# A change to a kernel

A Trainium2 kernel in raw Bass. Each change is traced through the code before it is run; then its result is given, and at the end why.

## The inputs

From the reference program:

~~~python
D_MODEL = 1024
BATCH = 1
SEQ = 256
DEPTH = 4
N_MIXERS = 3
N_A = (DEPTH + 2) // 3
N_B = (DEPTH + 1) // 3
N_C = DEPTH // 3
CONV_WIDTH = 3
RET_HEADS = 4
RET_DK = D_MODEL // RET_HEADS
RET_DV = 2 * RET_DK
RET_VDIM = RET_HEADS * RET_DV
RET_CHUNK = 128
ROPE_BASE = 10000.0
SGU_HALF = 3 * D_MODEL
SGU_GROUPS = 4
SGU_GD = SGU_HALF // SGU_GROUPS
SGU_CHUNK = 128
N_EXPERTS = 16
N_GROUPS = 4
EXPERTS_PER_GROUP = N_EXPERTS // N_GROUPS
TOP_K = 2
D_EXPERT = D_MODEL // 2
PLE_DIM = 256
ALPHA = (2 * DEPTH) ** 0.25
BETA = (8 * DEPTH) ** -0.25
LN_EPS = 1e-5
kernel_name = "hybrid_conv_retention_sgu_moe_deepnorm"
_drawn_inputs = setup_inputs
def setup_inputs(seed: int = 0) -> dict:
    key = jax.random.key(seed)
    ks = jax.random.split(key, 24)
    def nrm(k, shape, scale):
        return jax.random.normal(k, shape, jnp.float32) * scale
    return {
        "x": nrm(ks[0], (BATCH, SEQ, D_MODEL), 1.0),
        "p": nrm(ks[1], (DEPTH, BATCH, SEQ, PLE_DIM), 1.0),
        "a_w_in": nrm(ks[2], (N_A, D_MODEL, 3 * D_MODEL), D_MODEL ** -0.5),
        "a_conv_w": nrm(ks[3], (N_A, CONV_WIDTH, D_MODEL), CONV_WIDTH ** -0.5),
        "a_w_out": nrm(ks[4], (N_A, D_MODEL, D_MODEL), D_MODEL ** -0.5 * BETA),
        "b_w_in": nrm(ks[5], (N_B, D_MODEL, 2 * D_MODEL + 2 * RET_VDIM), D_MODEL ** -0.5),
        "b_w_out": nrm(ks[6], (N_B, RET_VDIM, D_MODEL), RET_VDIM ** -0.5 * BETA),
        "c_w_in": nrm(ks[7], (N_C, D_MODEL, 2 * SGU_HALF), D_MODEL ** -0.5),
        "c_ln_g": 1.0 + nrm(ks[8], (N_C, SGU_HALF), 0.02),
        "c_ln_b": nrm(ks[9], (N_C, SGU_HALF), 0.02),
        "c_w_s": nrm(ks[10], (N_C, SGU_GROUPS, SGU_CHUNK, SGU_CHUNK), 0.5 * SGU_CHUNK ** -0.5),
        "c_b_s": 1.0 + nrm(ks[11], (N_C, SGU_GROUPS, SGU_CHUNK), 0.1),
        "c_w_out": nrm(ks[12], (N_C, SGU_HALF, D_MODEL), SGU_HALF ** -0.5 * BETA),
        "router_w": nrm(ks[13], (D_MODEL, N_EXPERTS), D_MODEL ** -0.5),
        "router_b": nrm(ks[14], (N_EXPERTS,), 0.01),
        "moe_w_gate": nrm(ks[15], (DEPTH, N_EXPERTS, D_MODEL, D_EXPERT), D_MODEL ** -0.5),
        "moe_w_up": nrm(ks[16], (DEPTH, N_EXPERTS, D_MODEL, D_EXPERT), D_MODEL ** -0.5),
        "moe_w_down": nrm(ks[17], (DEPTH, N_EXPERTS, D_EXPERT, D_MODEL), D_EXPERT ** -0.5 * BETA),
        "ln_g": 1.0 + nrm(ks[18], (DEPTH, 2, D_MODEL), 0.02),
        "ln_b": nrm(ks[19], (DEPTH, 2, D_MODEL), 0.02),
        "ple_w_proj": nrm(ks[20], (DEPTH, PLE_DIM, D_MODEL), PLE_DIM ** -0.5),
        "ple_w_gate": nrm(ks[21], (DEPTH, D_MODEL, D_MODEL), D_MODEL ** -0.5),
        "ple_b_gate": nrm(ks[22], (DEPTH, D_MODEL), 0.02),
    }
def setup_inputs(seed=0):
    import zlib
    import numpy as np
    out = dict(_drawn_inputs(seed))
    spreads = {}
    factors = {'c_ln_g': 26.394, 'c_ln_b': 22.346, 'ple_b_gate': 3.499}
    for name, (base, spread) in spreads.items():
        noise = np.random.default_rng([zlib.crc32(name.encode()), seed]).standard_normal(out[name].shape)
        drawn = base * np.exp(spread * noise) if base else spread * noise
        out[name] = __import__('jax').numpy.asarray(drawn.astype(out[name].dtype))
    for name, factor in factors.items():
        out[name] = (out[name] * factor).astype(out[name].dtype)
    return out
~~~

## The kernel

This version passes the check below. Parts that the changes do not touch are left out, as marked.

~~~python
import numpy as np
import concourse.bass as bass
from concourse import mybir
from contextlib import ExitStack
P = 128
D = 1024
SEQ = 256
T = SEQ // P
DEPTH = 4
KD = D // P
NB = 512
HEADS, DK, DV = 4, 256, 512
# ... lines 13 to 16 left out
NE, NG = 16, 4
FE = D // 2
PLE = 256
ALPHA = float((2 * DEPTH) ** 0.25)
# ... lines 21 to 25 left out
PAIRS = NE // 2
# ... lines 27 to 31 left out
def slot_starts():
    at, out = 0, []
    for layer in range(DEPTH):
# ... lines 35 to 51 left out
    earlier = [m for m in range(n) if place_of[m] == place_of[n] and m not in skipped]
# ... lines 53 to 57 left out
def expert_stream():
    out = []
    for p in range(PAIRS):
        down = [[(p - 1, "down", 2 * c + a) for a in range(2)] for c in range(2)] if p else [[], []]
        gate, up = [[[(p, part, i)] for i in range(4)] for part in ("gate", "up")]
# ... lines 63 to 68 left out
STREAM = expert_stream()
# ... lines 70 to 76 left out
def expert_places():
    starts, out = slot_starts(), []
    for layer in range(DEPTH):
# ... lines 80 to 124 left out
def lay_out(A):
# ... lines 126 to 131 left out
    for layer in range(DEPTH):
# ... lines 133 to 143 left out
    out["const"] = np.concatenate([fixed, A["router_w"].reshape(KD, P, NE).transpose(1, 0, 2).reshape(P, -1),
                                   np.broadcast_to(A["router_b"], (P, NE)), conv, A["c_b_s"][0].T], 1)
# ... lines 146 to 150 left out
def build(nc, A, out):
# ... lines 152 to 159 left out
    with ctx:
# ... lines 161 to 194 left out
        widths = [P, P, P, HALF, 16, KD * NE, NE, 6 * KD, SGROUPS]
        ends = [sum(widths[:i + 1]) for i in range(len(widths))]
        parts = [const[:, e - w:e] for e, w in zip(ends, widths)]
        ident, before, causal, slot_no, lower, rw, rb, conv_w, sgu_b = parts
# ... lines 199 to 207 left out
        score = sb("score", T, NE)
        sel = sb("sel", T, NE)
# ... lines 210 to 213 left out
        chosen = sb("chosen", T, NE)
        cw = sb("cw", T, NE)
        den = sb("den", T)
        comb = sb("comb", T, NE)
        key = sb("key", T, NE)
        big = sb("big", NE)
# ... lines 220 to 223 left out
        psum = ctx.enter_context(nc.psum_tensor("psum", [P, 8, NB], F))
# ... lines 225 to 249 left out
        pick = view(EX, T * NE * HALF, "p (t n) -> p t n", of=work_r, t=T)
# ... lines 251 to 288 left out
        weights_used = sem("weights_used")
# ... lines 290 to 292 left out
        x_half_ready, x_tile_ready, half_done = sem("x_half_ready"), sem("x_tile_ready"), sem("half_done")
# ... lines 294 to 297 left out
        dve_step = sem("dve_step")
# ... lines 299 to 302 left out
        chosen_ready, rank_in_psum = sem("chosen_ready"), sem("rank_in_psum")
        flag_ready, pick_ready = sem("flag_ready"), sem("pick_ready")
# ... lines 305 to 312 left out
        proj_in_psum = [sem(f"proj_in_psum{i}") for i in range(DEPTH)]
        proj_ready = [sem(f"proj_ready{i}") for i in range(DEPTH)]
        z_ready = {i: sem(f"z_ready{i}") for i in range(0, DEPTH, 3)}
        mt_in_psum = [sem(f"mixT_in_psum{i}") for i in range(DEPTH)]
        mt_ready = [sem(f"mixT_ready{i}") for i in range(DEPTH)]
        conv_ready = {i: sem(f"conv_ready{i}") for i in range(0, DEPTH, 3)}
        conv_hi = {i: sem(f"conv_hi{i}") for i in range(0, DEPTH, 3)}
        gT_ready = {i: sem(f"gT_ready{i}") for i in range(0, DEPTH, 3)}
        tap_ready = {i: sem(f"tap_ready{i}") for i in range(0, DEPTH, 3)}
        pad_ready = {i: sem(f"pad_ready{i}") for i in range(0, DEPTH, 3)}
# ... lines 323 to 331 left out
        over = [{n: sem(f"over_{n}{i}") for n in ("full", "pick", "tensor", "scalar", "vector")} for i in range(DEPTH)]
# ... lines 333 to 357 left out
        def wait_block(eng, L, b, t, tile0):
            if t == 0:
                eng.wait_ge(tile0, b + 1)
            else:
                eng.wait_ge(weights_used, starts[L][0] + 2 * (b + 1))
        def wait_rows(eng, L, t, tile0, count, end):
            if t == 0:
                eng.wait_ge(tile0, count)
            else:
                eng.wait_ge(weights_used, end)
# ... lines 368 to 375 left out
        def quads(bank, n=4):
            return psum[:, bank, :].rearrange("p (j n) -> p j n", j=n)
        @block.sync
        def _(sp):
            def load(n):
                at, m = RAW_OF[n], dense_before(n, RAW_OF)
                between = [L for L in range(DEPTH) if m is not None and m < starts[L][2] <= n]
                if between:
                    sp.wait_ge(experts_used, last_use(between[-1], ("raw", at)))
                elif m is not None:
                    sp.wait_ge(weights_used, m + 1)
# ... lines 387 to 389 left out
            def wait_place(L, k):
# ... lines 391 to 395 left out
                elif kind == "raw":
                    sp.wait_ge(weights_used, max(m for m in range(n + 1) if RAW_OF[m] == i) + 1)
                elif kind == "high":
                    sp.wait_ge(weights_used, max(m for m in range(n) if HIGH_OF[m] == i) + 1)
                elif kind == "bias":
                    sp.wait_ge(x_tile_ready, 6 * L)
# ... lines 402 to 404 left out
                elif kind == "norm":
                    sp.wait_ge(x_tile_ready, 6 * L + 2)
                elif kind == "x":
                    sp.wait_ge(x_lo_ready, T * (L + 1))
                elif kind == "xg":
                    sp.wait_ge(weights_used, starts[L][0] + MIXER_SLOTS[L % 3][0])
                elif kind == "y":
                    sp.wait_ge(weights_used, n)
                elif kind == "emb":
                    sp.wait_ge(weights_used, n + 1)
                elif L % 3 == 0 and i < 3:
                    sp.wait_ge(mt_in_psum[L], (4, 4, 8)[i])
                elif L % 3 == 0:
                    sp.wait_ge(conv_ready[L], 1)
                elif L % 3 == 1 and i >= 2:
                    sp.wait_ge(o_in_psum, 8)
                elif L % 3 == 2 and i < 3:
                    sp.wait_ge(mt_in_psum[L], 4 * (i + 1))
                elif L % 3 == 1 and i == 1:
                    sp.wait_ge(weights_used, n)
                else:
                    sp.wait_ge(weights_used, starts[L][0] + 28)
            def load_expert(L, k):
                p, part, i = STREAM[k]
                wait_place(L, k)
                sp.dma_start(expert_slot(L, k), A["experts"][L, p, ROW[part] + i]
                             ).then_inc(expert_full[places[L][k]], 16)
            sp.dma_start(ident, A["const"][:, 0:P]).then_inc(s_ident, 16)
            load_x(0)
            for L in range(DEPTH):
                n_mixer, n_proj, n_gate = starts[L]
                early = iter(load_order[L])
                for n in range(n_mixer + (2 if L else 0), n_gate):
                    load(n)
                    for _ in range(BEHIND[L % 3].get(n - n_mixer, 0)):
                        load_expert(L, next(early))
                    if n == QUICK - 1:
                        load_x(1)
                    if n == 5:
                        sp.dma_start(const[:, P:], A["const"][:, P:]).then_inc(s_const, 16)
                for k in early:
                    load_expert(L, k)
                for n in range(n_gate, n_gate + (6 if L + 1 < DEPTH else 4)):
                    load(n)
                sp.wait_ge(flag_ready, L + 1)
                crowded = sp.value_load(flag[0:1, 0:1], min_val=0, max_val=NE)
                with sp.If(crowded > 0):
                    o = over[L]
                    sp.wait_ge(experts_used, EXPERT_SLOTS * (L + 1))
                    def load_four(p, b):
                        sp.dma_start(w_over, A["experts"][L, p, 4 * b:4 * b + 4].rearrange("s q n -> q s n")
                                     ).then_inc(o["full"], 16)
                    def load_rest(r, p):
                        wait_over(sp, L, "tensor", "gate", r, p)
                        load_four(p, 1)
                        wait_over(sp, L, "tensor", "up", r, p)
                        load_four(p, 2)
                    load_four(0, 0)
                    for r in range(ROUNDS):
                        with sp.Fori(0, PAIRS - 1) as p:
                            load_rest(r, p)
                            wait_over(sp, L, "tensor", "down", r, p)
                            load_four(p + 1, 0)
                        load_rest(r, PAIRS - 1)
                        if r + 1 < ROUNDS:
                            wait_over(sp, L, "tensor", "down", r, PAIRS - 1)
                            load_four(0, 0)
            for t in range(T):
                for c, ready in enumerate((x_half_ready, x_tile_ready)):
                    cols = slice(c * NB, (c + 1) * NB)
                    sp.wait_ge(ready, 2 * (3 * DEPTH - 1) + t + 1)
                    sp.dma_start(out[0, t * P:(t + 1) * P, cols], x[:, t, cols]).then_inc(s_out, 16)
            sp.wait_ge(s_out, 16 * 2 * T)
        @block.gpsimd
        def _(pool):
            nc.gpsimd.memset(ones[:, :], 1.0).then_inc(s_ones, 1)
            pool.wait_ge(slot_full[RAW_OF[1]], 16)
            pool.dma_start(p_in, A["p"][0, 0].rearrange("(t p) d -> p t d", p=P)).then_inc(p_loaded, 16)
            rows = [0]
            def spread(tile, ready, count):
                nc.gpsimd.partition_broadcast(tile, tile[0:1]).then_inc(ready, count)
            def load_norm(L, i):
                for a, name in enumerate(("ln_g", "ln_b")):
                    pool.dma_start(ln_par[0:1, a, :], A[name][L, i].unsqueeze(0)).then_inc(norm_row, 16)
                rows[0] += 32
                pool.wait_ge(norm_row, rows[0])
                spread(ln_par[:, :, :].rearrange("p a n -> p (a n)"), lnp_loaded, 32)
            pool.wait_ge(weights_used, 4)
            load_norm(0, 0)
            for L in range(DEPTH):
                if L % 3 == 2:
                    pool.wait_ge(x_tile_ready, 6 * L - 1)
                    pool.dma_start(sgu_w, A["c_w_s"][0].rearrange("g t s -> t g s")).then_inc(sw_loaded, 16)
                if L:
                    pool.wait_ge(x_tile_ready, 6 * L)
                    pool.dma_start(p_in, A["p"][L, 0].rearrange("(t p) d -> p t d", p=P)).then_inc(p_loaded, 16)
                if L % 3 == 1:
                    pool.dma_start(rot, A["rotary"]).then_inc(b_loaded, 16)
                    pool.dma_start(decay, A["decay"]).then_inc(b_loaded, 16)
                if L % 3 == 2:
                    for a, name in enumerate(("c_ln_g", "c_ln_b")):
                        pool.dma_start(c_ln[0:1, a, :], A[name][0].unsqueeze(0)).then_inc(gate_norm_row, 16)
                    pool.wait_ge(gate_norm_row, 32)
                    spread(c_ln[:, :, :].rearrange("p a n -> p (a n)"), c_loaded, 32)
                pool.wait_ge(experts_used, last_use(L, ("norm", 0)))
                load_norm(L, 1)
                pool.wait_ge(experts_used, last_use(L, ("bias", 0)))
                pool.dma_start(bgate[0:1, :], A["ple_b_gate"][L].unsqueeze(0)).then_inc(bias_row, 16)
                pool.wait_ge(bias_row, 16 * (L + 1))
                spread(bgate[:, :], bg_loaded, 16)
                if L + 1 < DEPTH:
                    pool.wait_ge(x_tile_ready, 6 * L + 4)
                    load_norm(L + 1, 0)
        @block.tensor
        def _(pe):
            mm = nc.tensor.matmul
            def quarters(n):
                return (w_hi[:, HIGH_OF[n], :].rearrange("p (j n) -> p j n", j=4),
                        w_lo[:, RAW_OF[n], :].rearrange("p (j n) -> p j n", j=4))
            def slot(n):
                pe.wait_ge(lo_ready, split_count(n))
                return quarters(n)
            def product(out, lhs, rhs, start, stop):
                mm(out, lhs[0], rhs[0], start=start, stop=False)
                mm(out, lhs[0], rhs[1], start=False, stop=False)
                return mm(out, lhs[1], rhs[0], start=False, stop=stop)
            def part(v, *at):
                return [a[at] for a in v]
            ALL = slice(None)
            def transpose4(bank, chunks):
                for i, c in enumerate(chunks):
                    last = nc.tensor.transpose(psum[:, bank, i * P:(i + 1) * P], c, ident[:, :])
                return last
            def keep_running(n, bank):
                for _ in range(n):
                    mm(psum[:, bank, :], constant[:, 0:P], constant[:, P:P + NB], start=True, stop=True)
            def transpose_tile(k, t):
                for q in range(2):
                    if k == 0:
                        pe.wait_ge(s_x[t], 16)
                    else:
                        pe.wait_ge((x_half_ready, x_tile_ready)[q], 2 * (k - 1) + t + 1)
                    transpose4(4 + 2 * t + q, [x[:, t, (4 * q + i) * P:(4 * q + i + 1) * P] for i in range(4)]
                               ).then_inc(xt_in_psum, 1)
            def keep_warm(n):
                for _ in range(n):
                    mm(psum[:, 7, 0:2 * P], warm[:, 0:P], warm[:, :], start=True, stop=True)
            def turned_tile(k, t):
                pe.wait_ge(xt_ready, low_parts(k, t, 1))
            def turned_quad(k, t, q):
                if q < whole_quads(k, t):
                    pe.wait_ge(xt_hi, 4 * k + 2 * t + q + 1)
                else:
                    pe.wait_ge(xt_ready, low_parts(k, t, q))
            def turn_p(L):
                pe.wait_ge(p_loaded, 16 * (L + 1))
                for t in range(T):
                    for j in range(2):
                        last = nc.tensor.transpose(psum[:, 3, j * SEQ + t * P:j * SEQ + (t + 1) * P],
                                                   p_in[:, t, j * P:(j + 1) * P], ident[:, :])
                last.then_inc(pt_in_psum, 1)
            def project_slot(L, q, t, i):
                n = starts[L][0] + 4 * q + i
                c, half = divmod(i, 2)
                if half == 0 and q:
                    pe.wait_ge(proj_ready[L], block_ready(q - 1, t, c))
                    if L % 3 == 1 and q == 5:
                        pe.wait_ge(g_ready, 2 * c + t + 1)
                w = quarters(n) if n < QUICK else slot(n)
                for j in range(4):
                    if n < QUICK and t == 0:
                        pe.wait_ge(quarter_lo, 4 * n + j + 1)
                    last = product(psum[:, 2 * t + c, :], part(xT, ALL, 4 * half + j, bass.ts(t, P)),
                                   part(w, ALL, j), half == 0 and j == 0, half == 1 and j == 3)
                if t == 1:
                    last.then_inc(weights_used, 1)
                elif half == 1:
                    last.then_inc(proj_in_psum[L], 1)
            def project_half(L, q, c):
                for i in range(2 * c, 2 * c + 2):
                    for t in range(T):
                        project_slot(L, q, t, i)
            def first_group(L):
                turned_tile(3 * L, 0)
                for i in range(4):
                    if i == 3:
                        transpose_tile(3 * L, 1)
                        if L % 3 == 2:
                            pe.wait_ge(sw_masked, 1)
                            transpose4(3, [sgu_w[:, g, :] for g in range(SGROUPS)]).then_inc(sw_in_psum, 1)
                    project_slot(L, 0, 0, i)
                turned_tile(3 * L, 1)
                if L % 3 == 2:
                    pe.wait_ge(sw_ready, 1)
                for i in range(4):
                    if i == 2:
# ... lines 601 to 604 left out
            def rows_slot(n, count, lhs, q, t, i, done):
# ... lines 606 to 610 left out
                for j, c in order:
                    last = product(psum[:, 2 * t + c, :], part(lhs, ALL, 2 * s + j, t),
                                   part(w, ALL, 2 * j + c), s == 0 and j == 0, s == count - 1 and j == 1)
                    if s == count - 1 and (j, c) == (1, 0) and done is not emb_in_psum:
                        last.then_inc(half_done, 1)
                if t == 1:
                    last.then_inc(weights_used, 1)
# ... lines 618 to 630 left out
            def gate_slot(L, t, i):
# ... lines 632 to 644 left out
                for j, c in order:
# ... lines 646 to 648 left out
                    else:
                        last = product(bank, part(xv, ALL, 2 * at + j, bass.ts(t, P)), part(w, ALL, 2 * j + c), start, stop)
                    if i == 3 and (j, c) == (1, 0):
                        last.then_inc(half_done, 1)
                if t:
                    last.then_inc(weights_used, 1)
# ... lines 655 to 805 left out
            def route(L):
                k = 3 * L + 1
                n_emb = starts[L][1]
                def logits(t):
                    for j in range(KD):
                        if j % 4 == 0:
                            pe.wait_ge(xt_hi, 4 * k + 2 * t + j // 4 + 1)
                        last = mm(psum[:, 4, t * NE:(t + 1) * NE], x_whole[:, j, t * P:(t + 1) * P], rw[:, j, :],
                                  start=j == 0, stop=j == KD - 1)
                    return last
                def embed(t, i):
# ... lines 817 to 819 left out
                    if i == 3:
                        last.then_inc(*((weights_used, 1) if t else (emb_in_psum, 1)))
# ... lines 822 to 836 left out
                mm(psum[:, 5, 0:T * NE], before[:, :], every, start=True, stop=False)
                mm(psum[:, 5, NE:2 * NE], ones[:, :], chosen[:, 0, :], start=False, stop=True
                   ).then_inc(rank_in_psum, 1)
                mm(psum[:, 4, 0:NE], ones[:, :], chosen[:, 0, :], start=True, stop=False)
                mm(psum[:, 4, 0:NE], ones[:, :], chosen[:, 1, :], start=False, stop=True
# ... lines 842 to 846 left out
            def columns(e):
                return slice(e * HALF, (e + 1) * HALF)
            def gather(Q, i, bank):
                for j in range(2):
                    chunk = slice((2 * i + j) * P, (2 * i + j + 1) * P)
# ... lines 852 to 869 left out
            def experts(L):
# ... lines 871 to 874 left out
                def wide(p, part, bank, s):
                    w = take(p, part, s)
# ... lines 877 to 917 left out
                pe.wait_ge(pick_ready, 2 * T * L + T)
# ... lines 919 to 927 left out
                crowded = pe.value_load(flag[0:1, 0:1], min_val=0, max_val=NE)
                pe.wait_ge(pick_ready, 2 * T * (L + 1))
# ... lines 930 to 1030 left out
            for L in range(DEPTH):
# ... lines 1032 to 1044 left out
                for i in range(4):
                    if i == 3 and L + 1 < DEPTH:
# ... lines 1047 to 1049 left out
        def _(act):
# ... lines 1051 to 1055 left out
            def split_slot(n):
                act.wait_ge(slot_full[RAW_OF[n]], raw_arrivals(n))
                for L in range(DEPTH):
# ... lines 1059 to 1061 left out
                if split_after(n) > 0:
                    act.wait_ge(weights_used, split_after(n))
                if n < QUICK:
                    for j in range(4):
                        cols = slice(j * NB, (j + 1) * NB)
# ... lines 1067 to 1100 left out
            def conv_mixer(L):
# ... lines 1102 to 1121 left out
                def save_gT(q):
                    for t in range(T):
                        act.wait_ge(conv_ready[L], 2 * q + t + 1)
                        at = (slice(None), slice(4 * q, 4 * q + 4), bass.ts(t, P))
# ... lines 1126 to 1208 left out
            def split_x(L, t):
                act.wait_ge(weights_used, starts[L][1])
                act.wait_ge(x_tile_ready, 6 * L + t + 1)
# ... lines 1212 to 1216 left out
            def route(L):
                act.wait_ge(logits_done, L + 1)
                copy(score[:, :, :], psum[:, 4, 0:T * NE].rearrange("p (t e) -> p t e", t=T), ACT.Sigmoid
                     ).then_inc(score_ready, 1)
            def experts(L):
# ... lines 1222 to 1255 left out
                stop[0] = starts[L + 1][2] if L + 1 < DEPTH else n_gate + 4
# ... lines 1257 to 1259 left out
                crowded = act.value_load(flag[0:1, 0:1], min_val=0, max_val=NE)
# ... lines 1261 to 1276 left out
            for L in range(DEPTH):
# ... lines 1278 to 1293 left out
                for t in range(T):
                    if t:
                        split_behind(starts[L][2] + 2)
                        if L + 1 < DEPTH:
                            save_tile(3 * L + 3, 0)
                        split_behind(starts[L][2] + 3)
                    for c in range(2):
                        cols = slice(c * NB, (c + 1) * NB)
# ... lines 1302 to 1304 left out
        def _(dve):
# ... lines 1306 to 1326 left out
            def split_slot(n):
                if n < QUICK:
                    for j in range(4):
                        cols = slice(j * NB, (j + 1) * NB)
# ... lines 1331 to 1334 left out
                for L in range(DEPTH):
# ... lines 1336 to 1344 left out
            def save_tile(k, t):
                for q in range(whole_quads(k, t), 2):
                    dve.wait_ge(xt_hi, 4 * k + 2 * t + q + 1)
                    at = (slice(None), slice(4 * q, 4 * q + 4), bass.ts(t, P))
# ... lines 1349 to 1378 left out
            def layer_norm(t, k, banks_read=None):
# ... lines 1380 to 1385 left out
                def subtract_mean(i):
                    cols = slice(i * NB, (i + 1) * NB)
# ... lines 1388 to 1391 left out
                for c, ready in enumerate((x_half_ready, x_tile_ready)):
                    cols = slice(c * NB, (c + 1) * NB)
                    stt(x[:, t, cols], x[:, t, cols], rstd, ln_par[:, 1, cols], ALU.mult, ALU.add).then_inc(ready, 1)
            def conv_mixer(L):
# ... lines 1396 to 1421 left out
                def weigh_quad(k):
                    q, t = divmod(k, 2)
                    at = (slice(None), slice(4 * q, 4 * q + 4), bass.ts(t, P))
                    dve.wait_ge(mt_in_psum[L], 4 + k + 1)
                    tt(bT[at], quad(4 + 2 * t + q), conv[at], ALU.mult).then_inc(conv_ready[L], 1)
                def save_quad(k):
                    q, t = divmod(k, 2)
                    at = (slice(None), slice(4 * q, 4 * q + 4), bass.ts(t, P))
# ... lines 1430 to 1449 left out
            def retention_mixer(L):
# ... lines 1451 to 1469 left out
                def save_rest(k):
                    h, c = divmod(k, 2)
                    dve.wait_ge(oT_hi, k + 1)
                    at = (slice(None), slice(4 * h, 4 * h + 4), bass.ts(c, P))
# ... lines 1474 to 1517 left out
            def sgu_mixer(L):
# ... lines 1519 to 1535 left out
                        v, (g, shift) = sv[:, t, 4 * b:4 * b + 4, :], [tiles(c_ln[:, a, b * NB:(b + 1) * NB]) for a in range(2)]
                        link(stt(v, v, mean, g, ALU.subtract, ALU.mult))
                        stt(v, v, rstd, shift, ALU.mult, ALU.add).then_inc(v_ready, 1)
                        if b % 2:
                            split_behind(n + 13 + 3 * t + b // 2)
                for used in range(19, 21):
                    split_behind(n + used)
                def gate(m):
                    for k in range(4 * m, 4 * m + 4):
                        b, c = divmod(k, 2)
                        us = su[:, c, 3 * b:3 * b + 3, :]
                        dve.wait_ge(vs_in_psum, k + 1)
                        stt(us, tiles(psum[:, 4 + k % 4, 0:SVB]), sgu_b[:, b // 2:b // 2 + 1], us, ALU.add, ALU.mult
                            ).then_inc(uv_ready, 1)
                def save_uvT(m):
                    for k in range(4 * m, 4 * m + 4):
                        s, t = divmod(k, 2)
                        dve.wait_ge(uv_hi, k + 1)
                        at = (slice(None), slice(4 * s, 4 * s + 4), t)
                        rest(uvT[1][at], quad(4 + k % 4), uvT[0][at]).then_inc(mt_ready[L], 1)
                dve.wait_ge(v_ready, 12)
                dve.wait_ge(proj_ready[L], 20)
                gate(0)
                split_behind(n + 21)
                gate(1)
                split_behind(n + 22)
                split_behind(n + 23)
                save_uvT(0)
                split_behind(n + 24)
                dve.wait_ge(proj_ready[L], 24)
                for q in range(2):
                    split_behind(n + 24 + 4 * q + 1)
                    split_behind(n + 24 + 4 * q + 2)
                    gate(q + 2)
                    split_behind(n + 24 + 4 * q + 3)
                    save_uvT(q + 1)
                    split_behind(n + 24 + 4 * q + 4)
            def split_x(L, t):
                dve.wait_ge(x_hi_ready, T * L + t + 1)
                rest(x_split[1][:, t, :], x[:, t, :], x_split[0][:, t, :]).then_inc(x_lo_ready, 1)
            def route(L):
                TG = T * NG
                low = lower.rearrange("p (i j) -> p i j", i=4)
                dve.wait_ge(score_ready, L + 1)
                link(tt(sel[:, :, :], score[:, :, :], rb.unsqueeze(1).broadcast_to([P, T, NE]), ALU.add))
                def after(count):
                    dve.wait_ge(dve_step, count)
                def compare(v, n, cmp):
                    other = v.unsqueeze(2).broadcast_to([P, n, 4, 4])
                    own = v.unsqueeze(3).broadcast_to([P, n, 4, 4])
                    step(tt(cmp[:, :, :, 4:8], other, own, ALU.is_equal))
                    step(tt(cmp[:, :, :, 0:4], other, own, ALU.is_gt))
                def break_ties(n, cmp):
                    step(tt(cmp[:, :, :, 4:8], cmp[:, :, :, 4:8], low.unsqueeze(1).broadcast_to([P, n, 4, 4]), ALU.mult))
                s8 = sel[:, :, :].rearrange("p t (g e) -> p (t g) e", g=NG)
                halves = s8.rearrange("p r (a b) -> p r a b", b=2)
                step(tt(sums[:, :, 0:4].rearrange("p r (i j) -> p r i j", i=2), s8[:, :, 0:2].unsqueeze(3).broadcast_to([P, TG, 2, 2]),
                        s8[:, :, 2:4].unsqueeze(2).broadcast_to([P, TG, 2, 2]), ALU.add))
                step(tt(sums[:, :, 4:6], halves[:, :, :, 0], halves[:, :, :, 1], ALU.add))
                compare(s8, TG, cmp1)
                after(steps[0] - 2)
                step(nc.vector.tensor_reduce(gscore[:, :, :].rearrange("p t g -> p (t g)"), sums[:, :, :], X, ALU.max))
                after(steps[0] - 1)
                break_ties(TG, cmp1)
                after(steps[0] - 1)
                compare(gscore[:, :, :], T, cmp2)
                after(steps[0] - 1)
                break_ties(T, cmp2)
                step(nc.vector.tensor_reduce(cnt[:, :], cmp1[:, :, :, :], X, ALU.add))
                after(steps[0] - 1)
                step(nc.vector.tensor_reduce(gcnt[:, :, :], cmp2[:, :, :, :], X, ALU.add))
                after(steps[0] - 1)
                step(ts(best[:, :, :], cnt[:, :, :], 1.5, None, ALU.is_lt))
                after(steps[0])
                stt(chosen[:, :, :].rearrange("p t (g e) -> p (t g) e", g=NG),
                    gcnt[:, :, :].rearrange("p t g -> p (t g)").unsqueeze(2).broadcast_to([P, TG, 4]), 0.5, best[:, :, :],
                    ALU.is_lt, ALU.mult).then_inc(chosen_ready, 1)
                dve.wait_ge(chosen_ready, L + 1)
                step(tt(cw[:, :, :], score[:, :, :], chosen[:, :, :], ALU.mult))
                split_x(L, 1)
                dve.wait_ge(rank_in_psum, 2 * L + 1)
                link(stt(key[:, :, :], psum[:, 5, 0:T * NE].rearrange("p (t e) -> p t e", t=T), 1.0,
                         chosen[:, :, :], ALU.add, ALU.mult))
                dve.wait_ge(rank_in_psum, 2 * (L + 1))
                step(ts(big[:, :], psum[:, 4, 0:NE], HALF + 0.5, None, ALU.is_gt))
                for part in (slice(0, 4), slice(4, NE)):
                    for t in range(T):
                        choose(t, part).then_inc(pick_ready, 1)
                link(nc.vector.tensor_reduce(den[:, :], cw[:, :, :], X, ALU.add))
                link(nc.vector.tensor_reduce(bigmax[:, :], big[:, :], X, ALU.max))
                nc.vector.tensor_copy(flag[:, :], bigmax[:, :]).then_inc(flag_ready, 1)
                link(nc.vector.reciprocal(den[:, :], den[:, :]))
                link(stt(comb[:, :, :], cw[:, :, :], 1 / ALPHA, den[:, :].unsqueeze(2).broadcast_to([P, T, NE]),
                         ALU.mult, ALU.mult))
                split_behind(starts[L][1] - 1)
            def choose(t, part):
                n = part.stop - part.start
                return tt(pick[:, t, part.start * HALF:part.stop * HALF].rearrange("p (e s) -> p e s", e=n),
                          slot_no.unsqueeze(1).broadcast_to([P, n, HALF]),
                          key[:, t, part].unsqueeze(2).broadcast_to([P, n, HALF]), ALU.is_equal)
            def weigh(of_pair, weight):
                return tt(pw[:, :, :].rearrange("p t (e s) -> p t e s", e=2),
                          of_pair.bitcast(F).rearrange("p t (e s) -> p t e s", e=2),
                          weight.unsqueeze(3).broadcast_to([P, T, 2, HALF]), ALU.mult)
            def experts(L):
                n_gate = starts[L][2]
                def save_y(p, c, bank):
                    dve.wait_ge(y_hi, 2 * (PAIRS * L + p) + c + 1)
                    cols = slice(c * NB, (c + 1) * NB)
                    high, low = outputs(L, p)
                    rest(low[:, cols], psum[:, bank, :], high[:, cols]).then_inc(y_ready, 1)
                def weigh_pair(p):
                    if p:
                        dve.wait_ge(place_in_psum, PAIRS * L + p)
                    else:
                        dve.wait_ge(pick_ready, 2 * T * (L + 1))
                    weigh(pick[:, :, p * P:(p + 1) * P], comb[:, :, 2 * p:2 * p + 2]).then_inc(pw_ready, 1)
                def silu(p):
                    dve.wait_ge(sig_ready, PAIRS * L + p + 1)
                    tt(hid, hid, psum[:, 4, :], ALU.mult).then_inc(silu_ready, 1)
                def save_place(p):
                    dve.wait_ge(place_in_psum, PAIRS * L + p + 1)
                    nc.vector.tensor_reduce(cg[:, p:p + 1], psum[:, 6, 0:SEQ], X, ALU.add).then_inc(cg_ready, 1)
                    if p == 2:
                        dve.wait_ge(put_done, 3 * L + 1)
                    elif p > 5:
                        dve.wait_ge(put_done, 3 * (L + 1))
                    ts(place_of(p), psum[:, 6, 0:SEQ], 0.0, None, ALU.is_gt).then_inc(place_ready, 1)
                def hidden(p):
                    dve.wait_ge(silu_ready, PAIRS * L + p + 1)
                    dve.wait_ge(cg_ready, PAIRS * L + p + 1)
                    dve.wait_ge(experts_used, expert_done(L, p, "up", 3))
                    stt(hid, psum[:, 5, :], cg[:, p:p + 1], hid, ALU.mult, ALU.mult).then_inc(h_ready, 1)
                weigh_pair(0)
                silu(0)
                for p in range(PAIRS - 1):
                    save_place(p)
                    weigh_pair(p + 1)
                    if p:
                        silu(p)
                        save_y(p - 1, 0, 6)
                        save_y(p - 1, 1, 6)
                    hidden(p)
                save_place(PAIRS - 1)
                silu(PAIRS - 1)
                save_y(PAIRS - 2, 0, 6)
                hidden(PAIRS - 1)
                save_y(PAIRS - 2, 1, 6)
                stop[0] = starts[L + 1][2] if L + 1 < DEPTH else n_gate + 4
                save_y(PAIRS - 1, 0, 4)
                save_y(PAIRS - 1, 1, 7)
                dve.wait_ge(put_half, L + 1)
                row_stats(0, 0)
                dve.wait_ge(flag_ready, L + 1)
                crowded = dve.value_load(flag[0:1, 0:1], min_val=0, max_val=NE)
                with dve.If(crowded > 0):
                    o = over[L]
                    dve.wait_ge(ffn_done, T * (L + 1))
                    rows = [(x[:, t, c * NB:(c + 1) * NB], psum[:, 2 * t + c, :]) for t in range(T) for c in range(2)]
                    for of_x, bank in rows:
                        nc.vector.tensor_copy(of_x, bank).then_inc(o["pick"], 1)
                    dve.wait_ge(o["pick"], 2 * T)
                    for r in range(ROUNDS):
                        i = PAIRS * r
                        if r:
                            dve.wait_ge(o["tensor"], len(OVER["tensor"]) * PAIRS * r)
                        ts(key[:, :, :], key[:, :, :], float(-HALF), None, ALU.add).then_inc(o["pick"], 1)
                        dve.wait_ge(o["pick"], 2 * T + (T + 1) * r + 1)
                        for t in range(T):
                            choose(t, slice(0, NE)).then_inc(o["pick"], 1)
                        dve.wait_ge(o["pick"], 2 * T + (T + 1) * (r + 1))
                        with dve.Fori(0, PAIRS) as p:
# ... lines 1708 to 1718 left out
                            for c in range(2):
                                cols = slice(c * NB, (c + 1) * NB)
# ... lines 1721 to 1735 left out
            for L in range(DEPTH):
# ... lines 1737 to 1766 left out
                for t in range(T):
                    if t and L + 1 < DEPTH:
                        save_tile(3 * L + 3, 0)
                        split_behind(n_gate + 2)
                    for c in range(2):
                        cols = slice(c * NB, (c + 1) * NB)
# ... lines 1773 to 1779 left out
                    for c, ready in enumerate((x_half_ready, x_tile_ready)):
                        cols = slice(c * NB, (c + 1) * NB)
# ... lines 1782 to 1800 left out
~~~

## The check

Each version is built for the chip and then run in the instruction-level simulator with its race detector on. The run must end, and the outputs must be finite and agree with the reference within bounds. A version can fail by a data race, a semaphore race, a deadlock, NaN or inf, wrong values, a read of memory that it has not written, or a refusal by the build. The simulator fills memory that was never written with NaN and refuses most reads of bytes that still belong to an earlier tile.

## Change 1, to the kernel above

~~~diff
--- before.py
+++ after.py
@@ -1616,11 +1616,12 @@
                 dve.wait_ge(rank_in_psum, 2 * L + 1)
                 link(stt(key[:, :, :], psum[:, 5, 0:T * NE].rearrange("p (t e) -> p t e", t=T), 1.0,
                          chosen[:, :, :], ALU.add, ALU.mult))
+                for t in range(T):
+                    choose(t, slice(0, 4)).then_inc(pick_ready, 1)
                 dve.wait_ge(rank_in_psum, 2 * (L + 1))
                 step(ts(big[:, :], psum[:, 4, 0:NE], HALF + 0.5, None, ALU.is_gt))
-                for part in (slice(0, 4), slice(4, NE)):
-                    for t in range(T):
-                        choose(t, part).then_inc(pick_ready, 1)
+                for t in range(T):
+                    choose(t, slice(4, NE)).then_inc(pick_ready, 1)
                 link(nc.vector.tensor_reduce(den[:, :], cw[:, :, :], X, ALU.add))
                 link(nc.vector.tensor_reduce(bigmax[:, :], big[:, :], X, ALU.max))
                 nc.vector.tensor_copy(flag[:, :], bigmax[:, :]).then_inc(flag_ready, 1)
~~~

### Trace

1. The diff has one hunk, in `route(L)` on the vector queue.
 - Added: two `choose(t, slice(0, 4))` directly after the `key` link, before `dve.wait_ge(rank_in_psum, 2 * (L + 1))`. They write `pick[:, t, 0:4*HALF]`, read `key` and `slot_no`, and increment `pick_ready`.
 - Replaced: the double loop becomes two `choose(t, slice(4, NE))`, still after `big`, which reads `psum[:, 4, 0:NE]`.

2. Counts of `pick_ready`. Before: (0:4, t0), (0:4, t1), (4:16, t0), (4:16, t1), so 4 per layer. After: the same four in the same order. For L=0, `2*T*L + T` = 2 marks the first part and `2*T*(L+1)` = 4 marks both. For L=1 the values are 6 and 8, for L=3 they are 14 and 16. Each threshold still names the same writes.

3. Is `key` complete before the moved reads? The Trainium skill's VectorE page warns that program order alone does not make a same-engine read after a write safe. `link(stt(key...))` still stands directly before. The body of `link` is left out, but `link(tt(sel...))` is followed at once by compares of `sel`, with no `after`, so link carries the wait. `slot_no` is a constant that the old loop read too. The operands stay in SBUF with unchanged shapes, which closes legality.

4. Is `pick` free that early? It is a view in `work_r`, so earlier users of those bytes matter. The moved writes lose only the second `rank_in_psum` wait. Between the two counts PE issues `mm(psum[:, 4, 0:NE], ones[:, :], chosen[:, 0, :], ...)` and its companion for `chosen[:, 1, :]`. They read `ones` and `chosen`, not `pick`. Any earlier PE read precedes the first count, and matmuls complete in program order as the skill's TensorE page states. No lost ordering on `pick` follows.

5. `step` and `link` counts: `choose` advances neither, and `big` is still one step before `link(den)`, whose wait covers it ahead of `bigmax`. `key` is read by four chooses as before. No counter shifts.

6. What else did the first two increments of `pick_ready` publish? Formerly the vector order was: wait for rank 2L+2, `ts(big, psum[:, 4, 0:NE], ...)`, then the chooses. A PE that had seen 2TL+T therefore came after the vector read of bank 4. Now the order is choose, choose, wait, `big`. At L=0 `pick_ready` can reach 2 while `big` has not read bank 4.

7. What does PE do at that count? `experts(L)` has `pe.wait_ge(pick_ready, 2 * T * L + T)`, then lines 919-927, then the value load of `flag` and `pe.wait_ge(pick_ready, 2 * T * (L + 1))`. The helper is `gather(Q, i, bank)` with two 128-row chunks per call, so a quad of experts fills 4*HALF = 256 columns twice, one whole 512-column bank, and four calls cover the eight chunks of D. The bank arguments lie in the omitted lines. Banks 0 to 3 carry the embedding products and later the expert sums (`2*t + c`), while 4 to 7 are the working banks. Four whole banks for the first quad point to 4 to 7, which includes bank 4.

8. Would another printed wait order that write after `big`? `flag_ready` follows `big` through `bigmax`, but PE needs it only for the value load that comes after the first waits. `rank_in_psum` is signalled by PE itself and says nothing of the vector read. The later `pick_ready` wait comes after. So no printed edge runs from the read of bank 4 by `big` to a first-quad gather into bank 4. The skill's PSUM page says that a TensorE write and a VectorE read in one bank and quadrant collide and are not arbitrated. An early gather would also overwrite the counts that set `flag`.

9. Bank 5 by contrast: the link on `key` completes the read of `psum[:, 5]` before either early choose, so a gather there stays ordered.

10. Deadlock: the second rank increment depends on `chosen`, not on `pick`, so moving the chooses adds no cycle.

11. Weighing: the counts, `key` and the `pick` space hold. The exposed access is the read of bank 4 by `big`, unordered with the first-quad gather that the earlier `pick_ready` releases. The exact bank of that gather is unseen, so this is likely and not certain. The forecast is a data race on PSUM bank 4.

Verdict before the run: it fails with a data race (chance of passing: 27 in 100).

### Result

The version failed with a data race.

~~~text
PsumBankConflict: PSUM bank conflict (core 0): PE WRITE(psum) and the earlier DVE READ(psum) both use PSUM bank 4, partitions 0-31, and nothing orders them: the earlier instruction is DVE instruction #114 and engine PE is only synchronized with DVE instructions through #113.
Prior Instruction I-11475 : DVE TensorScalarPtr wait:S[rank_in_psum]>=2 out=[dt.float32@big_set:[[16, 128], [1, 16]]] in=[dt.float32@psum_set+2048:[[4096, 128], [1, 16]], 64.5] op0=AluOpType.is_gt reverse0=False op1=AluOpType.bypass reverse1=False apply_transpose=False is_tensor_scalar_addr=False is_scalar_tensor_tensor=False is_tensor_tensor_scan=False negate_second_output=False  update:S[dve_step]++1
Current Instruction I-2373 :  PE Matmult wait:S[expert_full_bias0]>=16 out=[dt.float32@psum_set+2048:[[4096, 64], [1, 512]]] in=[dt.float32@expert_bias_58_set:[[2048, 128], [1, 512]], dt.float32@xg_63_set:[[4096, 128], [1, 64]]] start_tensor_calc=True stop_tensor_calc=False tile_size=(128, 64) tile_position=(0, 0) 
Prior Instruction Traceback:
  File
~~~

## Trying a fix

DVE #114 is `big`, which reads bank 4; the PE is ordered only through #113, the second early `choose`. Step 6 has the lost edge, but step 7 has the wrong writer. The message's PE write takes `xg_63` and a 512-column expert weight, so it is a first-layer gate or up product, likely issued through `wide`; `silu` reads its bank 4 later. The traceback is cut. Moving the `choose` pair above `big` let count `2 * T * L + T` = 2 no longer cover that read. The repair must order `big` before the products. The third `choose` follows `big`, so count `2 * T * L + T + 1` restores the edge. Waiting in `wide` leaves the early first-quad gather free; raising the first wait would not.

~~~diff
--- before.py
+++ after.py
@@ -874,4 +874,5 @@
                     return quarters_of(expert_slot(L, k))
                 def wide(p, part, bank, s):
+                    pe.wait_ge(pick_ready, 2 * T * L + T + 1)
                     w = take(p, part, s)
                     at = p % 2 * P
~~~

For layer 0 the count is 3, reached only by the first `choose(t, slice(4, NE))`, which stands behind `big` on the same queue, as the first part did before the change. Repeated waits in later calls are already satisfied. The third `choose` needs only the rank products that PE issues in `route`, so no deadlock appears. The remaining risk is that the left-out body writes bank 4 outside `wide`; the reported operands make that unlikely. Chance of passing: 86 in 100.

The patched version passed the check.

The run bears out that the reported product goes through `wide`, or at least follows a call of it on the PE queue, which the try could only guess from left-out lines. The patch cures the fault: `big` now precedes that product, and a gather that the PE issues before its first call of `wide` stays free; the order of those calls stands in left-out lines. It waits for one later `choose` as well, slightly more than `big` needs. A wait on `flag_ready` at the same line would also order it, but later. The patched version was not run on a chip.

## Why change 1 failed

The deciding rule is the message's: accesses by two engines to one PSUM bank need an order. The PSUM page says the same, by bank and quadrant. Before the change, each layer's increments of `pick_ready` came after that layer's read by `big`.

On a chip nothing orders the pair either: an overlap raises `PSUM_COLLISION`, and an earlier product would spoil the counts behind `flag`. How often the timing lets this happen is not run.

The trace in hindsight. The forecast was right. Step 6 decided it, and the message confirms it.

Step 7 named the wrong writer: "Four whole banks for the first quad point to 4 to 7, which includes bank 4". Steps 8 and 11 repeat the gather ("first-quad gather into bank 4"); the true pair is `big` and the later expert product. The patched version adds its wait in `wide`, not in `gather`, and passes, which speaks against a bank 4 gather at the early count.

The gather's banks rested on omitted lines, as step 7 said. Step 4's earlier users of `pick`, and the body of `link` in steps 3, 5 and 9, also rested on omitted lines; the patched version keeps the early chooses, and its run reported no fault there. The counts in step 2 recount correctly. Step 3 says that compares of `sel` follow `link(tt(sel...))` at once; in the code the two `sums` adds, which read `sel` through `s8`, come first, also with no `after` before them, so its inference is unchanged.

To carry over. When an increment is moved ahead of a PSUM access on its queue, list every bank and quadrant that the waiter on another engine accesses after that count, and look for another wait that orders the two accesses. Where the waiter's writes are left out, a consumer's read, such as the one of bank 4 in `silu`, shows a bank that is written.
